# A change to a kernel

A Trainium2 kernel in Tile. Each change is traced through the code before it is run; then its result is given, and at the end why.

## The inputs

From the reference program:

~~~python
D_MODEL = 1024
BATCH = 1
SEQ = 512
DEPTH = 1
H_A = 8
DK_A = 64
DV_A = 64
W_A = H_A * DV_A
CONV_K = 4
CHUNK = 64
H_B = 8
DH_B = 64
W_B = H_B * DH_B
HI = 8
DI = 64
TOPK_MAX = 256
Q_BLOCK = 128
ROT_DIM = DH_B // 4
ROPE_THETA = 500000.0
D_FF = 2816
PLE_DIM = 256
EPS = 1e-6
MIX_SIZES = (W_A, W_A, W_A, W_A, H_A, H_A,
             W_B, W_B, W_B, HI * DI, DI, HI,
             D_MODEL, D_MODEL)
MIX_COLS = sum(MIX_SIZES)
kernel_name = "hybrid_gdn_dsa_macaron_layer"
_drawn_inputs = setup_inputs
def setup_inputs(seed: int = 0) -> dict:
    key = jax.random.key(seed)
    ks = iter(jax.random.split(key, 40))
    f32 = jnp.float32
    L, D = DEPTH, D_MODEL
    def nrm(shape, fan_in):
        return jax.random.normal(next(ks), shape, f32) * (fan_in ** -0.5)
    def gain(shape):
        return 1.0 + 0.02 * jax.random.normal(next(ks), shape, f32)
    x = jax.random.normal(next(ks), (BATCH, SEQ, D), f32)
    p = jax.random.normal(next(ks), (DEPTH, BATCH, SEQ, PLE_DIM), f32)
    a_log = jnp.log(jax.random.uniform(next(ks), (L, H_A), f32, 1.0, 16.0))
    dt = jnp.exp(jax.random.uniform(next(ks), (L, H_A), f32, math.log(0.001), math.log(0.1)))
    dt_bias = dt + jnp.log(-jnp.expm1(-dt))
    return {
        "x": x,
        "p": p,
        "ffn1_norm_pre": gain((L, D)),
        "ffn1_norm_post": gain((L, D)),
        "ffn1_w_in": nrm((L, D, 2 * D_FF), D),
        "ffn1_w_out": nrm((L, D_FF, D), D_FF),
        "mix_norm_pre": gain((L, D)),
        "mix_norm_post": gain((L, D)),
        "mix_w_in": nrm((L, D, MIX_COLS), D),
        "conv_w": nrm((L, CONV_K, 3 * W_A), CONV_K),
        "a_log": a_log,
        "dt_bias": dt_bias,
        "dn_norm_g": gain((L, DV_A)),
        "idx_k_norm_g": gain((L, DI)),
        "w_br_a": nrm((L, W_A, D), W_A),
        "w_br_b": nrm((L, W_B, D), W_B),
        "mix_w_out": nrm((L, D, D), D),
        "ffn2_norm_pre": gain((L, D)),
        "ffn2_norm_post": gain((L, D)),
        "ffn2_w_in": nrm((L, D, 2 * D_FF), D),
        "ffn2_w_out": nrm((L, D_FF, D), D_FF),
        "ple_norm_pre": gain((L, D)),
        "ple_norm_post": gain((L, D)),
        "ple_w_gate": nrm((L, D, D), D),
        "ple_w_proj": nrm((L, PLE_DIM, D), PLE_DIM),
    }
def setup_inputs(seed=0):
    import zlib
    import numpy as np
    out = dict(_drawn_inputs(seed))
    spreads = {}
    factors = {'ffn1_norm_post': 3.006,
     'mix_norm_post': 4.682,
     'dn_norm_g': 16.342,
     'idx_k_norm_g': 30.776,
     'ffn2_norm_pre': 22.813,
     'ffn2_norm_post': 35.961,
     'ple_norm_pre': 32.154,
     'ple_norm_post': 23.688}
    for name, (base, spread) in spreads.items():
        noise = np.random.default_rng([zlib.crc32(name.encode()), seed]).standard_normal(out[name].shape)
        drawn = base * np.exp(spread * noise) if base else spread * noise
        out[name] = __import__('jax').numpy.asarray(drawn.astype(out[name].dtype))
    for name, factor in factors.items():
        out[name] = (out[name] * factor).astype(out[name].dtype)
    return out
~~~

## The kernel

This version passes the check below. Parts that the changes do not touch are left out, as marked.

~~~python
from contextlib import ExitStack
import concourse.bass as bass
import concourse.tile as tile
from concourse import mybir
from concourse._compat import with_exitstack
F32 = mybir.dt.float32
F32R = mybir.dt.float32r
AF = mybir.ActivationFunctionType
ALU = mybir.AluOpType
AX = mybir.AxisListType
PSUM = bass.MemoryType.PSUM
DRAM = bass.MemoryType.DRAM
T = 512
D = 1024
KT = 8
FT = 22
EPS = 1e-6
BIG = 1e30
FILL = -3.3e38
TAKEN = -3.4e38
C_ID, C_TRI, C_CB, C_COS, C_SIN = 0, 128, 256, 384, 416
C_N = 448
P_CONV, P_ALOG, P_DT, P_DN, P_IK = 0, 48, 56, 64, 128
P_N = 192
G_F1, G_MIX, G_F2, G_PLE = 0, 2, 4, 6
@with_exitstack
def layer_kernel(ctx, tc, x, pT, wf1, wo1, wfm, wsm, wtm, wbr, wout, wf2, wo2, wgate, wproj,
                 gains, consts, params, out, dbg=None):
    nc = tc.nc
    V, A, G, PE, SY = nc.vector, nc.scalar, nc.gpsimd, nc.tensor, nc.sync
    cp = ctx.enter_context(tc.tile_pool(name="cp", bufs=1))
    wp = ctx.enter_context(tc.tile_pool(name="wp", bufs=3))
    up = ctx.enter_context(tc.tile_pool(name="up", bufs=1))
    sp = ctx.enter_context(tc.tile_pool(name="sp", bufs=2))
    hp = ctx.enter_context(tc.tile_pool(name="hp", bufs=1))
    dp = ctx.enter_context(tc.tile_pool(name="dp", bufs=1, space=DRAM))
    pp_ = ctx.enter_context(tc.tile_pool(name="psum", bufs=4, space=PSUM))
# ... lines 38 to 40 left out
    def pool(name, side="left"):
        return tc.tile_pool(name=name, bufs=1, reuse_waits="tile", side=side)
    def mmp(name="mm"):
        return pp_.tile([128, 512], F32, name=name, tag="mm")
    def axp(name="ax"):
        return pp_.tile([128, 512], F32, name=name, tag="ax")
    def dump(name, ap):
        if dbg is not None and name in dbg:
            SY.dma_start(dbg[name], ap)
    cst = cp.tile([128, C_N], F32, name="cst")
    prm = cp.tile([128, P_N], F32, name="prm")
    ident = cst[:, C_ID:C_ID + 128]
# ... lines 53 to 56 left out
    ones = cp.tile([128, 128], F32, name="ones")
    V.memset(ones, 1.0)
    mhalf = cp.tile([128, 32], F32, name="mhalf")
    V.memset(mhalf, -0.5)
    def rsqrt(out_, in_, n, inner=None):
        e = mhalf[:, :n]
        if inner:
            e = e.rearrange("p (a b) -> p a b", b=inner)
        G.tensor_tensor(out_, in_, e, op=ALU.pow)
    def gain_row(i):
        return bass.AP(tensor=gains.tensor, offset=gains.offset + i * D, ap=[[0, 128], [1, D]])
    def wchunk(src, n=1024, dst=None):
        raw = wp.tile([128, 1024], F32, name="raw", tag="raw", bufs=2)
        SY.dma_start(raw[:, :n], src)
        if dst is None:
            hi = wp.tile([128, 1024], F32R, name="whi", tag="whi", bufs=3)
            lo = wp.tile([128, 1024], F32R, name="wlo", tag="wlo", bufs=3)
        else:
            hi, lo = dst
        A.copy(hi[:, :n], raw[:, :n])
        V.tensor_sub(lo[:, :n], raw[:, :n], hi[:, :n].bitcast(F32))
        return hi, lo
    def mm3(ps, l, r, start, stop):
        PE.matmul(ps, l[0], r[0], start=start, stop=False)
        PE.matmul(ps, l[0], r[1], start=False, stop=False)
        PE.matmul(ps, l[1], r[0], start=False, stop=stop)
    def cols(pair, a, b):
        return pair[0][:, a:b], pair[1][:, a:b]
    def tr(dst, src, n=128):
        PE.transpose(dst, src, ident[:n, :n])
    SEG = (slice(0, 256), slice(256, 512))
    ALL = slice(0, T)
    def new_u():
        return (up.tile([128, KT, T], F32R, name="uhi"), up.tile([128, KT, T], F32R, name="ulo"))
    def u_at(u, k, n):
        return u[0][:, k, n], u[1][:, k, n]
    def inv_rms(ss, half):
        ms = sp.tile([128, 1], F32, name="ms", bufs=4)
        f = 4.0 if half else 1.0
        V.tensor_scalar(ms, ss, f / D, f * EPS, op0=ALU.mult, op1=ALU.add)
        r = sp.tile([128, 1], F32, name="rinv", bufs=4)
        rsqrt(r, ms, 1)
        return r
    def make_u(tt, h, gn, u, t):
        hs = sp.tile([128, 1], F32, name="hs", bufs=4)
# ... lines 102 to 104 left out
        tk = slice(tt * 128, tt * 128 + 128)
# ... lines 106 to 114 left out
    def out_proj(nj, load, lhs, order1, order2, held, half, ys, gp, finish, evac=None, lead=0):
        sums = [sp.tile([128, 2], F32, name=f"sums{tt}", bufs=1) for tt in range(4)]
        junk = env.tail.tile([128, T], F32, name="junk")
        def part(ps, tt, w, j, start, stop):
            tk = slice(tt * 128, tt * 128 + 128)
            for i in range(2):
                mm3(ps, lhs(2 * j + i, tk), cols(w, i * 512, i * 512 + 512), start and i == 0, stop and i == 1)
        def done(tt, ch, ps):
            c = slice(ch * 512, ch * 512 + 512)
            src = ps
            if evac is not None:
                src = evac(tt, c, ps)
            A.activation(junk, src, AF.Square, accum_out=sums[tt][:, ch:ch + 1])
            V.tensor_tensor(ys[tt][:, c], src, gp[:, c], op=ALU.mult)
        def close(tt):
            ss = sp.tile([128, 1], F32, name="ss", bufs=4)
            V.tensor_tensor(ss, sums[tt][:, 0:1], sums[tt][:, 1:2], op=ALU.add)
            finish(tt, inv_rms(ss, half))
# ... lines 133 to 153 left out
    def start_tiles(tiles, u):
        for si, n in enumerate(SEG):
            for i, (w, r, ev) in enumerate(tiles):
                ps = (mmp if si == 0 else axp)("p0")
                for k in range(KT):
                    mm3(ps[:r, n], cols(w, k * r, (k + 1) * r), u_at(u, k, n), k == 0, k == KT - 1)
                ev(n, ps)
    def sandwich_tail(h, ys, gn, u):
        def finish(tt, r):
            V.scalar_tensor_tensor(h[:, tt, :], ys[tt], r, h[:, tt, :], op0=ALU.mult, op1=ALU.add)
            make_u(tt, h, gn, u, ys[tt])
        return finish
    def start_weights(fp, wf):
        for i in range(4):
            dst = None
            if i >= 2:
                dst = (fp.tile([128, 1024], F32R, name=f"xh{i}", tag=f"hid{10 + 2 * i}"),
                       fp.tile([128, 1024], F32R, name=f"xl{i}", tag=f"hid{11 + 2 * i}"))
            yield wchunk(wf[i], dst=dst)
    def ffn(fp, wf, wo, h, u, gi, gn_i, first):
# ... lines 174 to 176 left out
        def ev(f, part):
            def run(n, ps):
                if part == 0:
                    t = g[f] = sp.tile([128, T], F32, name="gt", tag="t512", bufs=2)
                    A.activation(t[:, n], ps[:, n], AF.Silu)
                else:
                    t = g[f]
                    V.tensor_tensor(t[:, n], ps[:, n], t[:, n], op=ALU.mult)
                    A.copy(hid[f][:, 0, n], t[:, n])
                    V.tensor_sub(hid[f][:, 1, n], t[:, n], hid[f][:, 0, n].bitcast(F32))
            return run
        def hid_tile(f):
            return fp.tile([128, 2, T], F32R, name=f"hid{f}")
# ... lines 190 to 199 left out
        gp = fp.tile([128, D], F32, name="gp")
        gn = fp.tile([128, D], F32, name="gn")
        A.dma_start(gp, gain_row(gi))
        A.dma_start(gn, gain_row(gn_i))
        ys = [fp.tile([128, D], F32, name=f"ys{tt}") for tt in range(4)]
        u2 = new_u()
        def load(ch, j, a):
            dst = None
            if a is not None and a < 3:
                dst = [fp.tile([128, 1024], F32R, name=f"xo{a}{i}", tag=f"hid{2 * a + i}") for i in range(2)]
            return wchunk(wo[ch, j], dst=dst)
# ... lines 211 to 214 left out
    hdram = dp.tile([128, 4, D], F32, name="hdram")
    gd = dp.tile([16, 128, T], F32, name="gd")
    ybd = dp.tile([128, KT, T], F32, name="ybd")
    dgd = dp.tile([4, 32, 32, 32], F32, name="dgd")
    zd = dp.tile([4, 32, 32, 32], F32, name="zd")
    rowd = dp.tile([2, 4, 8, 128], F32, name="rowd")
    h = hp.tile([128, 4, D], F32, name="h", tag="hz")
    with pool("f1") as fp:
        gn = fp.tile([128, D], F32, name="gn")
        xt = [fp.tile([128, D], F32, name=f"ys{i}") for i in range(2)]
        grow = fp.tile([128, D], F32, name="grow", tag="hid20")
# ... lines 226 to 231 left out
        for tt in range(2, 4):
# ... lines 233 to 242 left out
        for tt in range(4):
            make_u(tt, h, gn, u, xt[tt % 2])
        u = ffn(fp, wf1, wo1, h, u, G_F1 + 1, G_MIX, first)
        for tt in range(4):
            SY.dma_start(hdram[:, tt, :], h[:, tt, :])
    dump("h1", hdram)
    with pool("mx") as mx:
        mix_pool = ExitStack()
        mp = mix_pool.enter_context(pool("mixp"))
        sm = mp.tile([128, 4, 88], F32, name="sm")
        def fm_mm(ps, w):
            for k in range(KT):
                mm3(ps, cols(w, k * 128, (k + 1) * 128), u_at(u, k, ALL), k == 0, k == KT - 1)
        def conv_mm(j):
            w = wchunk(wfm[j])
            ps = mmp("pc")
            fm_mm(ps, w)
            y = sp.tile([128, T], F32, name="cy", tag="t512", bufs=2)
            cw = prm[:, P_CONV + 4 * j:P_CONV + 4 * j + 4]
            A.activation(y, ps, AF.Copy, scale=cw[:, 3:4])
            for i in (2, 1, 0):
                d = 3 - i
                V.scalar_tensor_tensor(y[:, d:], ps[:, :T - d], cw[:, i:i + 1], y[:, d:], op0=ALU.mult, op1=ALU.add)
            if j < 8:
                dst = (qT, kT)[j // 4][:, j % 4, :]
            else:
                dst = mx.tile([128, T], F32, name="vfm", tag="gst", bufs=2)
            A.activation(dst, y, AF.Silu)
            return dst
        def conv_tr(j, dst):
            pr = j % 4
            pt = axp("pct")
            for c in range(4):
                tr(pt[:, c * 128:c * 128 + 128], dst[:, c * 128:c * 128 + 128])
            pt = pt.rearrange("p (c h d) -> p c h d", h=2, d=64)
            hs = slice(2 * pr, 2 * pr + 2)
            def by_head(a):
                return a[:, :, hs][:, :, :, None].to_broadcast([128, 4, 2, 64])
            def tok(a):
                return a[:, :, pr * 128:pr * 128 + 128].rearrange("p c (h d) -> p c h d", d=64)
            if j < 8:
                sq = mx.tile([128, T], F32, name="sq", tag="grl", bufs=2).rearrange("p (c h d) -> p c h d", h=2, d=64)
                A.activation(sq, pt, AF.Square)
                V.tensor_reduce((ssq, ssk)[j // 4][:, :, hs], sq, axis=AX.X, op=ALU.add)
            if j >= 8:
                V.tensor_tensor(tok(vbt), pt, by_head(rkb), op=ALU.mult)
            elif j >= 4:
                V.tensor_tensor(tok(kd), pt, by_head(ex[:, 2]), op=ALU.mult)
        def gate_ev(j):
            t = mx.tile([128, T], F32, name="gst", bufs=2)
            def run(n, ps):
                A.activation(t[:, n], ps[:, n], AF.Tanh, scale=0.5)
                if n.stop == T:
                    SY.dma_start(gd[j], t)
            return run
        def gate_tile(j):
            w = wchunk(wfm[12 + j])
            pg = mmp("pg")
            fm_mm(pg, w)
            gate_ev(j)(ALL, pg)
        def gate_load(j):
            t = mx.tile([128, T], F32, name="grl", bufs=2)
            SY.dma_start(t, gd[j])
            return t
        def tm_group(g, evac, after=None):
            for ch in range(2):
                w = [wchunk(wtm[4 * g + 2 * ch + i]) for i in range(2)]
                for tt in range(4):
                    tk = slice(tt * 128, tt * 128 + 128)
                    ps = mmp("ptm")
                    for k in range(KT):
                        c = (k % 4) * 256
                        mm3(ps[:, :256], u_at(u, k, tk), cols(w[k // 4], c, c + 256), k == 0, k == KT - 1)
                    evac(tt, slice(ch * 256, ch * 256 + 256), ps[:, :256])
                    if after is not None:
                        after()
        sx = [mp.tile([128, 2, 1024], F32R, name="sx0", tag="kT"), mp.tile([128, 2, 1024], F32R, name="sx1", tag="kd")]
        sx = [None, None] + [(t[:, 0], t[:, 1]) for t in sx]
        smT = sp.tile([128, T], F32, name="smT", tag="t512", bufs=2)
        start_tiles([(wchunk(wsm, 704, dst=sx[0]), 88, lambda n, ps: A.copy(smT[:88, n], ps[:88, n]))] +
                    [(wchunk(wfm[12 + j], dst=sx[i + 1]), 128, gate_ev(j)) for i, j in enumerate((8, 9, 10))], u)
        kT = mp.tile([128, 4, T], F32, name="kT")
        kd = mp.tile([128, 4, T], F32, name="kd")
        vbt = mp.tile([128, 4, T], F32, name="vbt")
        att_pool, dsa_pool, gdn_pool = ExitStack(), ExitStack(), ExitStack()
        tp = att_pool.enter_context(pool("att", "right"))
        ap = dsa_pool.enter_context(pool("dsa"))
        qT = mp.tile([128, 4, T], F32, name="qT", tag="qT")
        pst = axp("psmt")
        for tt in range(4):
# ... lines 333 to 335 left out
        def rope(x, hd):
            xv = x.rearrange("p t (h d) -> p t h d", d=64)
            a, b = xv[:, :, :, 0:8], xv[:, :, :, 8:16]
            cb = cos[:, :, None, :].to_broadcast([128, 4, hd, 8])
            sb = sin[:, :, None, :].to_broadcast([128, 4, hd, 8])
            t = [ap.tile([128, 4, hd, 8], F32, name=f"rp{i}", tag=f"rp{i}_{hd}", bufs=1) for i in range(4)]
            V.tensor_tensor(t[0], a, cb, op=ALU.mult)
            V.tensor_tensor(t[1], b, sb, op=ALU.mult)
            V.tensor_tensor(t[2], b, cb, op=ALU.mult)
            V.tensor_tensor(t[3], a, sb, op=ALU.mult)
            V.tensor_tensor(a, t[0], t[1], op=ALU.subtract)
            V.tensor_tensor(b, t[2], t[3], op=ALU.add)
        hz = hp.tile([128, 2, 4, T], F32, name="hz")
        qbT, kbT = hz[:, 0], hz[:, 1]
        ki = ap.tile([128, 4, 128], F32, name="ki")
        kiT = ap.tile([128, T], F32, name="kiT")
        wq = ap.tile([128, 4, 8], F32, name="wq")
        V.tensor_scalar(wq, sm[:, :, 80:88], 8.0 ** -0.5, None, op0=ALU.mult)
        ks = sm[:, :, 16:80]
        ksq = ap.tile([128, 4, 64], F32, name="ksq", bufs=1)
        A.activation(ksq, ks, AF.Square)
        kss = sp.tile([128, 4], F32, name="kss", bufs=1)
        V.tensor_reduce(kss, ksq, axis=AX.X, op=ALU.add)
        V.tensor_scalar(kss, kss, 1.0 / 64, EPS, op0=ALU.mult, op1=ALU.add)
        rki = sp.tile([128, 4], F32, name="rki", bufs=1)
# ... lines 361 to 366 left out
        def tm_to_fm(src, dst):
            for pr in range(4):
                pt = axp("ptr")
                for tt in range(4):
                    tr(pt[:, tt * 128:(tt + 1) * 128], src[:, tt, pr * 128:(pr + 1) * 128])
                A.copy(dst[:, pr, :], pt)
        def group_rope(g, f, tag, dst, after=None):
            x = ap.tile([128, 4, T], F32, name=f"tm{g}", tag=tag)
            tm_group(g, lambda tt, c, ps: A.activation(x[:, tt, c], ps, AF.Copy, scale=f), after)
            rope(x, 8)
            tm_to_fm(x, dst)
        qiT = ap.tile([128, 4, T], F32, name="qiT", tag="qi")
        group_rope(0, 0.125, "tmA", qiT)
        pki = axp("pki")
        for tt in range(4):
# ... lines 382 to 384 left out
        for tt in range(1, 4):
            S = 128 * (tt + 1)
            sc = tp.tile([128, S], F32, name=f"sc{tt}")
            for hd in range(8):
# ... lines 389 to 392 left out
                rl = tp.tile([128, T], F32, name="rl", tag="at", bufs=3)
# ... lines 394 to 405 left out
        def drip(n):
            for _ in range(min(n, len(rounds))):
                tt, r = rounds.pop(0)
                sc = works[tt - 1]
                m8 = sp.tile([128, 8], F32, name="m8", bufs=3)
                V.max(m8, sc)
                V.match_replace(sc, m8, sc, TAKEN)
                if r == 15:
                    V.tensor_scalar(sc, sc, TAKEN, BIG, op0=ALU.not_equal, op1=ALU.mult)
        def g32(name):
            return mp.tile([128, 4, 8], F32, name=name)
        def bc64(ap_):
            return ap_[:, :, None].to_broadcast([128, 8, 64])
        def v64(ap_):
            return ap_.rearrange("p (h d) -> p h d", d=64)
        xa, ax_, e, s_, s2, acc, g_, beta = [g32(n) for n in ("xa", "axx", "ee", "ss", "s2", "sacc", "gg", "beta")]
# ... lines 422 to 424 left out
        V.tensor_scalar(s_, e, 2.0, None, op0=ALU.add)
        V.reciprocal(s_, s_)
        V.tensor_tensor(s_, s_, e, op=ALU.mult)
        V.tensor_tensor(s2, s_, s_, op=ALU.mult)
# ... lines 429 to 432 left out
        V.scalar_tensor_tensor(acc, acc, 2.0, s_, op0=ALU.mult, op1=ALU.mult)
        V.scalar_tensor_tensor(acc, xa, 0.0, acc, op0=ALU.max, op1=ALU.add)
        eal = mp.tile([128, 8], F32, name="eal")
        A.activation(eal, prm[:, P_ALOG:P_ALOG + 8], AF.Exp)
        V.scalar_tensor_tensor(g_, acc, -1.0, eal[:, None, :].to_broadcast([128, 4, 8]),
                               op0=ALU.mult, op1=ALU.mult)
        A.activation(beta, sm[:, :, 8:16], AF.Exp, scale=-1.0)
        V.tensor_scalar(beta, beta, 1.0, None, op0=ALU.add)
        V.reciprocal(beta, beta)
        pgc = axp("pgc")
        PE.matmul(pgc[:, 0:32], tri, g_.rearrange("p a b -> p (a b)"), start=True, stop=True)
        PE.matmul(pgc[:, 32:64], ones, g_.rearrange("p a b -> p (a b)"), start=True, stop=True)
        gcs = mp.tile([128, 3, 4, 8], F32, name="gcs")
        A.copy(gcs[:, 0], pgc[:, 0:32].rearrange("p (a b) -> p a b", b=8))
        A.copy(gcs[:, 1], pgc[:, 32:64].rearrange("p (a b) -> p a b", b=8))
        V.tensor_tensor(gcs[:, 2], gcs[:, 1], gcs[:, 0], op=ALU.subtract)
        ex = mp.tile([128, 3, 4, 8], F32, name="ex")
        A.activation(ex, gcs, AF.Exp)
        ngc = g32("ngc")
        V.tensor_scalar(ngc, gcs[:, 0], -1.0, None, op0=ALU.mult)
        dump("gg", g_)
        group_rope(1, -0.125, "tmC", qbT, lambda: drip(1))
        group_rope(2, 1.0, "tmA", kbT, lambda: drip(1))
        vb = tp.tile([128, 4, T], F32, name="vb")
        tm_group(3, lambda tt, c, ps: A.activation(vb[:, tt, c], ps, AF.Copy), lambda: drip(1))
        dsa_pool.close()
        for j in range(11, 14):
            gate_tile(j)
            drip(4)
        ssq, ssk, rq, rk, s8, s82, rkb, sbt = [g32(n) for n in ("ssq", "ssk", "rq", "rk", "s8", "s82", "rkb", "sbt")]
        rows = mp.tile([128, 2, 4, 8], F32, name="rows")
        late = []
        for j in list(range(4, 8)) + list(range(4)) + list(range(8, 12)):
            drip(1)
            late.append((j, conv_mm(j)))
            if j != 4:
                conv_tr(*late.pop(0))
            if j == 0:
                V.tensor_scalar(ssk, ssk, EPS, None, op0=ALU.add)
                rsqrt(rk, ssk, 32, 8)
            if j == 2:
                tc.keep_in_program_order(V.tensor_tensor(rkb, rk, beta, op=ALU.mult))
                V.tensor_copy(rows[:, 0], gcs[:, 0])
                V.tensor_tensor(rows[:, 1], rkb, rk, op=ALU.mult)
                V.scalar_tensor_tensor(sbt, rows[:, 1], -1.0, ex[:, 0], op0=ALU.mult, op1=ALU.mult)
            if j == 8:
                V.tensor_scalar(ssq, ssq, EPS, None, op0=ALU.add)
                rsqrt(rq, ssq, 32, 8)
            if j == 10:
                tc.keep_in_program_order(V.tensor_scalar(s8, rq, 0.125, None, op0=ALU.mult))
                V.tensor_tensor(s82, s8, s8, op=ALU.mult)
        drip(99)
        for j in range(14, 16):
            gate_tile(j)
        prow = axp("prow")
        tr(prow[:64, 0:128], rows.rearrange("p s a b -> p (s a b)"))
        rowT = mp.tile([128, 128], F32, name="rowT")
        A.copy(rowT[:64], prow[:64, 0:128])
        SY.dma_start(rowd.rearrange("s a b t -> (s a b) t"), rowT[:64])
        gp = gdn_pool.enter_context(pool("gdn"))
        BT = gp.tile([128, 32, 128], F32, name="BT")
        KQs = gp.tile([128, 32, 128], F32, name="KQs")
        def chunk_blocks():
            for c in range(4):
                tk = slice(c * 128, c * 128 + 128)
                us = slice(8 * c, 8 * c + 8)
                kbr = mx.tile([128, 4, 128], F32, name="kbr", tag="grl", bufs=2)
                for hh in range(2):
                    SY.dma_start(kbr[64 * hh:64 * hh + 64], rowd[1, c, hh::2][None].to_broadcast([64, 4, 128]))
                V.tensor_tensor(kbr, kT[:, :, tk], kbr, op=ALU.mult)
                for h4 in range(2):
                    DT = sp.tile([128, 4, 128], F32, name="DT", tag="t512", bufs=2)
                    SY.dma_start(DT, rowd[0, c, 4 * h4:4 * h4 + 4][None].to_broadcast([128, 4, 128]))
                    G.affine_select(DT, DT, pattern=[[0, 4], [1, 128]], compare_op=ALU.is_ge, fill=-BIG,
                                    base=0, channel_multiplier=-1)
                    V.tensor_tensor(DT, DT, gcs[:, 0, c, 4 * h4:4 * h4 + 4][:, :, None].to_broadcast([128, 4, 128]),
                                    op=ALU.subtract)
                    A.activation(DT, DT, AF.Exp)
                    pA = [mmp("pA") for _ in range(2)]
                    for i2 in range(2):
                        pr = 2 * h4 + i2
                        for hh in range(2):
                            hb = slice(64 * hh, 64 * hh + 64)
                            PE.matmul(pA[hh][:, i2 * 128:i2 * 128 + 128], kT[hb, pr, tk], kbr[hb, pr, :],
                                      start=True, stop=True)
                            PE.matmul(pA[hh][:, 256 + i2 * 128:384 + i2 * 128], kT[hb, pr, tk], qT[hb, pr, tk],
                                      start=True, stop=True)
                    for hh in range(2):
                        u0 = 8 * c + 4 * h4 + hh
                        d2 = DT[:, hh::2, :]
                        for dst, o in ((BT, 0), (KQs, 256)):
                            V.tensor_tensor(dst[:, u0:u0 + 3:2, :], pA[hh][:, o:o + 256].rearrange("p (a b) -> p a b", b=128),
                                            d2, op=ALU.mult)
                    yield
                for b in range(4):
                    bs = slice(32 * b, 32 * b + 32)
                    SY.dma_start(dgd[b, us].rearrange("u j i -> j u i"), BT[bs, us, bs])
        blocks = chunk_blocks()
        ob_hi = mx.tile([128, 4, T], F32R, name="ob_hi", tag="oa")
        ob_lo = mx.tile([128, 4, T], F32R, name="ob_lo", tag="ol")
        units = [(tt, 2 * p + i) for p in range(4) for tt in (3, 0, 2, 1) for i in range(2)]
        ats, pts, pos = {}, {}, {}
        def att_soft(i):
            tt, hd = units[i]
            S = 128 * (tt + 1)
            b, pr = 64 * (hd % 2), hd // 2
            pa = axp("pat")
            PE.matmul(pa[:, :S], qbT[b:b + 64, pr, tt * 128:tt * 128 + 128], kbT[b:b + 64, pr, :S],
                      start=True, stop=True)
            at = tp.tile([128, T], F32, name="at", bufs=3)
            nm = sp.tile([128, 1], F32, name="nm", bufs=4)
            V.tensor_tensor_reduce(at[:, :S], pa[:, :S], bias[tt], 1.0, BIG, ALU.add, ALU.min, nm)
            sm1 = sp.tile([128, 1], F32, name="sm1", bufs=4)
            A.activation(at[:, :S], at[:, :S], AF.Exp, bias=nm, scale=-1.0, accum_out=sm1)
            rs = sp.tile([128, 1], F32, name="rs", bufs=4)
            V.reciprocal(rs, sm1)
            dg = tp.tile([128, 128], F32, name="dg", bufs=3)
            V.tensor_scalar(dg, ident, rs, None, op0=ALU.mult)
            ats[i] = at, dg
        def att_tr(i):
            tt, hd = units[i]
            S = 128 * (tt + 1)
            at, dg = ats.pop(i)
            ppt = axp("ppt")
            for s_ in range(tt + 1):
                PE.matmul(ppt[:, s_ * 128:(s_ + 1) * 128], at[:, s_ * 128:(s_ + 1) * 128], dg, start=True, stop=True)
            pt = tp.tile([128, T], F32, name="pt", bufs=2)
            (A.copy if hd % 4 else V.tensor_copy)(pt[:, :S], ppt[:, :S])
            pts[i] = pt
        def att_pv(i):
            tt, hd = units[i]
            tk = slice(tt * 128, tt * 128 + 128)
            b, pr = 64 * (hd % 2), hd // 2
            if hd % 2 == 0:
                pos[0] = mmp("pob")
            po, pt = pos[0], pts.pop(i)
            for s_ in range(tt + 1):
                PE.matmul(po[b:b + 64, 0:128], vb[:, s_, hd * 64:(hd + 1) * 64],
                          pt[:, s_ * 128:(s_ + 1) * 128], start=s_ == 0, stop=s_ == tt)
            if hd % 2 == 1:
                A.activation(ob_hi[:, pr, tk], po[:, 0:128], AF.Copy, scale=0.5)
                V.scalar_tensor_tensor(ob_lo[:, pr, tk], po[:, 0:128], 0.5, ob_hi[:, pr, tk].bitcast(F32),
                                       op0=ALU.mult, op1=ALU.subtract)
        for i in range(len(units) + 3):
            if i < len(units):
                att_soft(i)
            if i >= 4 and i % 3 == 1:
                next(blocks, None)
            if i == 1:
                conv_tr(*late.pop())
            if 0 <= i - 2 < len(units):
                att_tr(i - 2)
            if 0 <= i - 3 < len(units):
                att_pv(i - 3)
        dump("obT", ob_hi.bitcast(F32))
        for _ in blocks:
            pass
        att_pool.close()
        gp2 = gdn_pool.enter_context(pool("gdn2", "right"))
        def g2(name, shape=(128, T)):
            return gp2.tile(list(shape), F32, name=name, tag="g2", bufs=8)
        def g4(name, shape=(128, 32, 32)):
            return gp2.tile(list(shape), F32, name=name, tag="g4", bufs=2)
        hz = hp.tile([128, 4, 32, 32], F32, name="hz2", tag="hz")
        Dg, Zt = hz[:, 0], hz[:, 1]
        SY.dma_start(Dg, dgd.rearrange("b u j i -> (b u) j i"))
        V.memset(Zt, 0.0)
        V.memset(Zt.rearrange("p a b -> p (a b)")[:, 0:1024:33], 1.0)
        ztmp = gp2.tile([128, 256], F32, name="ztmp")
        for j in range(31):
            n, m = j + 1, 31 - j
            tv = ztmp[:, 0:n * m].rearrange("p (a b) -> p a b", b=m)
            V.tensor_tensor(tv, Zt[:, 0:n, j:j + 1].to_broadcast([128, n, m]),
                            Dg[:, j:j + 1, j + 1:32].to_broadcast([128, n, m]), op=ALU.mult)
            V.tensor_tensor(Zt[:, 0:n, j + 1:32], Zt[:, 0:n, j + 1:32], tv, op=ALU.subtract)
        for m2 in range(4):
            wb = wchunk(wbr[m2])
            for mi in range(2):
                m = 2 * m2 + mi
                py = mmp("pyb")
                for k in range(4):
                    c = mi * 512 + k * 128
                    mm3(py, cols(wb, c, c + 128), (ob_hi[:, k, :], ob_lo[:, k, :]), k == 0, k == 3)
                t = gate_load(8 + m)
                y = mx.tile([128, T], F32, name="yb", tag="gst", bufs=2)
                V.scalar_tensor_tensor(y, t, 1.0, py, op0=ALU.add, op1=ALU.mult)
                SY.dma_start(ybd[:, m, :], y)
        oah = mx.tile([128, 4, 4, 128], F32R, name="oah", tag="oa")
        zst = mx.tile([128, 4, T], F32, name="zst", tag="ol")
        zs = [zst[:, tt] for tt in range(4)]
        oaT = zst.rearrange("p c (k t) -> p c k t", t=128)
        tm_group(4, lambda tt, c_, ps: A.activation(zs[tt][:, c_], ps, AF.Silu))
        for tt in range(4):
            G.tensor_tensor(v64(zs[tt]), v64(zs[tt]),
                            prm[:, None, P_DN:P_DN + 64].to_broadcast([128, 8, 64]), op=ALU.mult)
        SY.dma_start(zd.rearrange("b u c i -> (b u) c i"), Zt)
        Z = hp.tile([128, 32, 128], F32, name="Z", tag="hz")
        G.memset(Z, 0.0)
        ZC = g4("ZC")
        for b in range(4):
            SY.dma_start(ZC[32 * b:32 * b + 32], zd[b].rearrange("u c i -> c u i"))
        for b in range(4):
            bs = slice(32 * b, 32 * b + 32)
            SY.dma_start(Z[bs, :, bs], zd[b].rearrange("u c i -> c u i"))
        XC = g4("XC")
        V.transpose(XC.rearrange("p a b -> p (a b)"), ZC.rearrange("p a b -> p (a b)"))
        Sb = [sp.tile([128, 4, 128], F32, name=f"S{i}", tag="t512", bufs=2) for i in range(2)]
# ... lines 640 to 642 left out
        def levels(c):
            us = slice(8 * c, 8 * c + 8)
            pw = axp("pw")
            for i in range(8):
                u_ = 8 * c + i
                for p0 in (0, 64):
                    PE.matmul(pw[p0 + 32:p0 + 64, i * 32:i * 32 + 32], BT[p0:p0 + 32, u_, p0 + 32:p0 + 64],
                              XC[p0:p0 + 32, u_, :], start=True, stop=True, tile_position=(p0, p0 + 32))
            yield
            WN = g2("WN", (128, 2, 8, 32))
            W, NX = WN[:, 0], WN[:, 1]
            for p0 in (32, 96):
                A.copy(W[p0:p0 + 32], pw[p0:p0 + 32, 0:256].rearrange("p (a b) -> p a b", b=32))
            pdx = axp("pdx")
            for i in range(8):
                u_ = 8 * c + i
                for p0 in (32, 96):
                    PE.matmul(pdx[p0:p0 + 32, i * 32:i * 32 + 32], ZC[p0:p0 + 32, u_, :], W[p0:p0 + 32, i, :],
                              start=True, stop=True, tile_position=(p0, p0))
            yield
            XW = g2("XW", (128, 8, 64))
            X11 = XW[0:64]
            V.memset(X11[0:32, :, 32:64], 0.0)
            V.tensor_copy(X11[0:32, :, 0:32], XC[0:32, us, :])
            V.tensor_copy(X11[32:64, :, 32:64], XC[32:64, us, :])
            V.tensor_scalar(X11[32:64, :, 0:32], pdx[32:64, 0:256].rearrange("p (a b) -> p a b", b=32), -1.0, None, op0=ALU.mult)
# ... lines 669 to 684 left out
        def chain(c):
            tk = slice(c * 128, c * 128 + 128)
            S0, S1 = Sb[c % 2], Sb[(c + 1) % 2]
            KQ = KQs[:, 8 * c:8 * c + 8]
# ... lines 689 to 735 left out
            fa = sp.tile([128, 8], F32, name="fa", bufs=2)
# ... lines 737 to 741 left out
        def finish_b(c):
            o, fa = os_[c]
            tc.keep_in_program_order(V.tensor_tensor(fa, fa, s8[:, c, :], op=ALU.mult))
            V.tensor_tensor(v64(o), v64(o), bc64(fa), op=ALU.mult)
            V.tensor_tensor(o, o, zs[c], op=ALU.mult)
        def finish_c(c):
            o, _ = os_[c]
            pot = axp("pot")
            for pr in range(4):
                t = PE.transpose(pot[:, pr * 128:pr * 128 + 128], o[:, pr * 128:pr * 128 + 128], ident)
                if pr == 0:
                    tc.keep_in_program_order(t)
            pot = pot.rearrange("p (a b) -> p a b", b=128)
            A.activation(oah[:, c], pot, AF.Copy, scale=0.5)
            V.tensor_scalar(oaT[:, c], pot, 0.5, None, op0=ALU.mult)
        steps = [levels(c) for c in range(4)]
        for _ in range(4):
# ... lines 759 to 772 left out
        with pool("tail") as tl:
            env.tail = tl
            mgh = tl.tile([128, KT, T], F32R, name="mgh")
            mgl = tl.tile([128, KT, T], F32R, name="mgl")
            gpt = tl.tile([128, D], F32, name="gp")
            gnt = tl.tile([128, D], F32, name="gn")
            ys = [tl.tile([128, D], F32, name=f"ys{tt}") for tt in range(2)]
            oal = tl.tile([128, 4, 4, 128], F32R, name="oal")
            ys += [tl.tile([128, D], F32, name=f"ys{tt}") for tt in range(2, 4)]
            for c in range(4):
                V.tensor_sub(oal[:, c], oaT[:, c], oah[:, c].bitcast(F32))
            h = hp.tile([128, 4, D], F32, name="h2", tag="hz")
            for tt in range(4):
                SY.dma_start(h[:, tt, :], hdram[:, tt, :])
            for m2 in range(4):
                wb = wchunk(wbr[4 + m2])
                for mi in range(2):
# ... lines 790 to 795 left out
                    ybm = mx.tile([128, T], F32, name="ybm", tag="gst", bufs=2)
# ... lines 797 to 805 left out
            xo = {0: [tl.tile([128, 1024], F32R, name=f"xo{i}") for i in range(2)],
                  1: [tl.tile([128, 1024], F32R, name=f"xp{i}") for i in range(2)]}
# ... lines 808 to 815 left out
    with pool("pl") as pp:
        env.tail = pp
        wg = [(pp.tile([128, 1024], F32R, name=f"wgh{i}"), pp.tile([128, 1024], F32R, name=f"wgl{i}"))
              for i in range(7)]
        pt_ = [t.rearrange("p (k t) -> p k t", t=T) for t in wchunk(pT)]
        gp = pp.tile([128, D], F32, name="gp")
        A.dma_start(gp, gain_row(G_PLE + 1))
        proj = [pp.tile([128, D], F32, name=f"pj{tt}") for tt in range(4)]
        ys = [pp.tile([128, D], F32, name=f"ys{tt}") for tt in range(4)]
# ... lines 825 to 832 left out
        def load(ch, j, a):
            return wchunk(wgate[ch, j], dst=wg[1 + j] if ch == 0 else wg[3 + j] if j >= 2 else None)
        def sig_mul(tt, c, ps):
            A.activation(ys[tt][:, c], ps, AF.Tanh, scale=0.5)
            V.scalar_tensor_tensor(proj[tt][:, c], ys[tt][:, c], 1.0, proj[tt][:, c], op0=ALU.add, op1=ALU.mult)
            return proj[tt][:, c]
        def finish(tt, r):
            for c in (slice(0, 512), slice(512, 1024)):
                V.scalar_tensor_tensor(h[:, tt, c], ys[tt][:, c], r, h[:, tt, c], op0=ALU.mult, op1=ALU.add)
                SY.dma_start(out[tt][:, c], h[:, tt, c])
        out_proj(4, load, lambda k, tk: u_at(u, k, tk), list(range(4)), list(range(4)), 4, False, ys, gp, finish,
                 evac=sig_mul, lead=2)
_G = ["ffn1_norm_pre", "ffn1_norm_post", "mix_norm_pre", "mix_norm_post",
      "ffn2_norm_pre", "ffn2_norm_post", "ple_norm_pre", "ple_norm_post"]
_ARGS = ["x", "pT", "wf1", "wo1", "wfm", "wsm", "wtm", "wbr", "wout", "wf2", "wo2", "wgate", "wproj",
# ... lines 848 to 856 left out
    def fm(w):
        k, n = w.shape
        return w.reshape(k // 128, 128, n // 128, 128).transpose(2, 1, 0, 3).reshape(n // 128, 128, k)
    def ffn_in(w):
        g, u = fm(w[:, :2816]), fm(w[:, 2816:])
        return np.stack([g, u], axis=1).reshape(44, 128, 1024)
    out = {}
    def tm(w):
        k, n = w.shape
        return w.reshape(k // 256, 2, 128, 2, 512).transpose(3, 0, 2, 1, 4).reshape(2, k // 256, 128, 1024)
# ... lines 867 to 883 left out
    pr = np.zeros((128, P_N), np.float32)
# ... lines 885 to 898 left out
    for at, f in ((C_COS, np.cos), (C_SIN, np.sin)):
# ... lines 900 to 902 left out
def kernel(**inputs):
    import numpy as np
    import concourse.bacc as bacc
    from concourse.bass_utils import run_bass_kernel_spmd
    nc = bacc.Bacc("TRN2", target_bir_lowering=False, num_devices=1)
    arrays = _layout(**inputs)
    args = [nc.dram_tensor(n, arrays[n].shape, F32, kind="ExternalInput").ap() for n in _ARGS]
    args.append(nc.dram_tensor("out", (4, 128, 1024), F32, kind="ExternalOutput").ap())
    with tile.TileContext(nc, schedule_with_timeline_sim=True) as tc:
        layer_kernel(tc, *args)
    r = run_bass_kernel_spmd(nc, [arrays], core_ids=[0])
    return np.asarray(r.results[0]["out"]).reshape(1, 512, 1024)
~~~

## The check

Each version is built for the chip and then run in the instruction-level simulator with its race detector on. The run must end, and the outputs must be finite and agree with the reference within bounds. A version can fail by a data race, a semaphore race, a deadlock, NaN or inf, wrong values, a read of memory that it has not written, or a refusal by the build. The simulator fills memory that was never written with NaN and refuses most reads of bytes that still belong to an earlier tile. Tile gives a tile its slot at its first write; tiles of one tag take their slots in the order in which the code first writes them, while other ready work may be reordered; a deadlock over slots is found when the kernel is built. The race detector takes semaphore waits and drains, with what follows from them, as order. Queue order serves between TensorE's matmuls and transposes, except in the row-tile case below; on another engine it does not order a compute instruction's write after an earlier compute instruction's read, whatever the distance. It also counts as data races, when nothing orders them, two engines on one PSUM bank and 32-partition quadrant, reads included; two matmuls from different row tiles of one tiling mode into one bank and quadrant; and two Pool instructions in which different Q7 cores both read or both write the same 16 partitions, the cores being counted from each operand's start partition. A wait on an engine's compute instruction covers its earlier compute instructions. Most reads of SBUF or PSUM bytes last written under another tensor's name are refused, padding included.

## Change 1, to the kernel above

~~~diff
--- before.py
+++ after.py
@@ -461,34 +461,6 @@
             drip(4)
         ssq, ssk, rq, rk, s8, s82, rkb, sbt = [g32(n) for n in ("ssq", "ssk", "rq", "rk", "s8", "s82", "rkb", "sbt")]
         rows = mp.tile([128, 2, 4, 8], F32, name="rows")
-        late = []
-        for j in list(range(4, 8)) + list(range(4)) + list(range(8, 12)):
-            drip(1)
-            late.append((j, conv_mm(j)))
-            if j != 4:
-                conv_tr(*late.pop(0))
-            if j == 0:
-                V.tensor_scalar(ssk, ssk, EPS, None, op0=ALU.add)
-                rsqrt(rk, ssk, 32, 8)
-            if j == 2:
-                tc.keep_in_program_order(V.tensor_tensor(rkb, rk, beta, op=ALU.mult))
-                V.tensor_copy(rows[:, 0], gcs[:, 0])
-                V.tensor_tensor(rows[:, 1], rkb, rk, op=ALU.mult)
-                V.scalar_tensor_tensor(sbt, rows[:, 1], -1.0, ex[:, 0], op0=ALU.mult, op1=ALU.mult)
-            if j == 8:
-                V.tensor_scalar(ssq, ssq, EPS, None, op0=ALU.add)
-                rsqrt(rq, ssq, 32, 8)
-            if j == 10:
-                tc.keep_in_program_order(V.tensor_scalar(s8, rq, 0.125, None, op0=ALU.mult))
-                V.tensor_tensor(s82, s8, s8, op=ALU.mult)
-        drip(99)
-        for j in range(14, 16):
-            gate_tile(j)
-        prow = axp("prow")
-        tr(prow[:64, 0:128], rows.rearrange("p s a b -> p (s a b)"))
-        rowT = mp.tile([128, 128], F32, name="rowT")
-        A.copy(rowT[:64], prow[:64, 0:128])
-        SY.dma_start(rowd.rearrange("s a b t -> (s a b) t"), rowT[:64])
         gp = gdn_pool.enter_context(pool("gdn"))
         BT = gp.tile([128, 32, 128], F32, name="BT")
         KQs = gp.tile([128, 32, 128], F32, name="KQs")
@@ -501,7 +473,7 @@
                     SY.dma_start(kbr[64 * hh:64 * hh + 64], rowd[1, c, hh::2][None].to_broadcast([64, 4, 128]))
                 V.tensor_tensor(kbr, kT[:, :, tk], kbr, op=ALU.mult)
                 for h4 in range(2):
-                    DT = sp.tile([128, 4, 128], F32, name="DT", tag="t512", bufs=2)
+                    DT = tp.tile([128, 4, 128], F32, name="DT", tag="at", bufs=3)
                     SY.dma_start(DT, rowd[0, c, 4 * h4:4 * h4 + 4][None].to_broadcast([128, 4, 128]))
                     G.affine_select(DT, DT, pattern=[[0, 4], [1, 128]], compare_op=ALU.is_ge, fill=-BIG,
                                     base=0, channel_multiplier=-1)
@@ -528,10 +500,41 @@
                     bs = slice(32 * b, 32 * b + 32)
                     SY.dma_start(dgd[b, us].rearrange("u j i -> j u i"), BT[bs, us, bs])
         blocks = chunk_blocks()
-        ob_hi = mx.tile([128, 4, T], F32R, name="ob_hi", tag="oa")
-        ob_lo = mx.tile([128, 4, T], F32R, name="ob_lo", tag="ol")
+        ztmp = gp.tile([128, 256], F32, name="ztmp")
+        late = []
+        for j in list(range(4, 8)) + list(range(4)) + list(range(8, 12)):
+            drip(1)
+            late.append((j, conv_mm(j)))
+            if j != 4:
+                conv_tr(*late.pop(0))
+            if j == 0:
+                V.tensor_scalar(ssk, ssk, EPS, None, op0=ALU.add)
+                rsqrt(rk, ssk, 32, 8)
+            if j == 2:
+                tc.keep_in_program_order(V.tensor_tensor(rkb, rk, beta, op=ALU.mult))
+                V.tensor_copy(rows[:, 0], gcs[:, 0])
+                V.tensor_tensor(rows[:, 1], rkb, rk, op=ALU.mult)
+                V.scalar_tensor_tensor(sbt, rows[:, 1], -1.0, ex[:, 0], op0=ALU.mult, op1=ALU.mult)
+                prow = axp("prow")
+                tr(prow[:64, 0:128], rows.rearrange("p s a b -> p (s a b)"))
+                rowT = mp.tile([128, 128], F32, name="rowT")
+                A.copy(rowT[:64], prow[:64, 0:128])
+                SY.dma_start(rowd.rearrange("s a b t -> (s a b) t"), rowT[:64])
+            if j >= 9:
+                next(blocks)
+            if j == 8:
+                V.tensor_scalar(ssq, ssq, EPS, None, op0=ALU.add)
+                rsqrt(rq, ssq, 32, 8)
+            if j == 10:
+                tc.keep_in_program_order(V.tensor_scalar(s8, rq, 0.125, None, op0=ALU.mult))
+                V.tensor_tensor(s82, s8, s8, op=ALU.mult)
+        drip(99)
+        for j in range(14, 16):
+            gate_tile(j)
+            next(blocks)
+        obt = mx.tile([128, 4, T], F32, name="obt", tag="oa")
         units = [(tt, 2 * p + i) for p in range(4) for tt in (3, 0, 2, 1) for i in range(2)]
-        ats, pts, pos = {}, {}, {}
+        ats, pts, pos, rss = {}, {}, {}, {}
         def att_soft(i):
             tt, hd = units[i]
             S = 128 * (tt + 1)
@@ -544,67 +547,78 @@
             V.tensor_tensor_reduce(at[:, :S], pa[:, :S], bias[tt], 1.0, BIG, ALU.add, ALU.min, nm)
             sm1 = sp.tile([128, 1], F32, name="sm1", bufs=4)
             A.activation(at[:, :S], at[:, :S], AF.Exp, bias=nm, scale=-1.0, accum_out=sm1)
-            rs = sp.tile([128, 1], F32, name="rs", bufs=4)
+            rs = sp.tile([128, 1], F32, name="rs", bufs=6)
             V.reciprocal(rs, sm1)
-            dg = tp.tile([128, 128], F32, name="dg", bufs=3)
-            V.tensor_scalar(dg, ident, rs, None, op0=ALU.mult)
-            ats[i] = at, dg
+            ats[i] = at
+            rss[i] = rs
         def att_tr(i):
             tt, hd = units[i]
             S = 128 * (tt + 1)
-            at, dg = ats.pop(i)
+            at = ats.pop(i)
             ppt = axp("ppt")
             for s_ in range(tt + 1):
-                PE.matmul(ppt[:, s_ * 128:(s_ + 1) * 128], at[:, s_ * 128:(s_ + 1) * 128], dg, start=True, stop=True)
+                tr(ppt[:, s_ * 128:(s_ + 1) * 128], at[:, s_ * 128:(s_ + 1) * 128])
             pt = tp.tile([128, T], F32, name="pt", bufs=2)
             (A.copy if hd % 4 else V.tensor_copy)(pt[:, :S], ppt[:, :S])
             pts[i] = pt
         def att_pv(i):
             tt, hd = units[i]
-            tk = slice(tt * 128, tt * 128 + 128)
-            b, pr = 64 * (hd % 2), hd // 2
             if hd % 2 == 0:
                 pos[0] = mmp("pob")
             po, pt = pos[0], pts.pop(i)
+            c = slice(64 * (hd % 2), 64 * (hd % 2) + 64)
             for s_ in range(tt + 1):
-                PE.matmul(po[b:b + 64, 0:128], vb[:, s_, hd * 64:(hd + 1) * 64],
-                          pt[:, s_ * 128:(s_ + 1) * 128], start=s_ == 0, stop=s_ == tt)
-            if hd % 2 == 1:
-                A.activation(ob_hi[:, pr, tk], po[:, 0:128], AF.Copy, scale=0.5)
-                V.scalar_tensor_tensor(ob_lo[:, pr, tk], po[:, 0:128], 0.5, ob_hi[:, pr, tk].bitcast(F32),
-                                       op0=ALU.mult, op1=ALU.subtract)
+                PE.matmul(po[:, c], pt[:, s_ * 128:(s_ + 1) * 128], vb[:, s_, hd * 64:(hd + 1) * 64],
+                          start=s_ == 0, stop=s_ == tt)
+            A.activation(obt[:, tt, hd * 64:hd * 64 + 64], po[:, c], AF.Copy, scale=rss.pop(i))
+        def solve():
+            dz = mx.tile([128, 2, 32, 32], F32, name="dz", tag="ol")
+            Dg, Zt = dz[:, 0], dz[:, 1]
+            SY.dma_start(Dg, dgd.rearrange("b u j i -> (b u) j i"))
+            V.memset(Zt, 0.0)
+            V.memset(Zt.rearrange("p a b -> p (a b)")[:, 0:1024:33], 1.0)
+            for j in range(31):
+                n, m = j + 1, 31 - j
+                tv = ztmp[:, 0:n * m].rearrange("p (a b) -> p a b", b=m)
+                V.tensor_tensor(tv, Zt[:, 0:n, j:j + 1].to_broadcast([128, n, m]),
+                                Dg[:, j:j + 1, j + 1:32].to_broadcast([128, n, m]), op=ALU.mult)
+                V.tensor_tensor(Zt[:, 0:n, j + 1:32], Zt[:, 0:n, j + 1:32], tv, op=ALU.subtract)
+            SY.dma_start(zd.rearrange("b u c i -> (b u) c i"), Zt)
+            ZC, XC, Z = Dg, Zt, BT
+            for b in range(4):
+                SY.dma_start(ZC[32 * b:32 * b + 32], zd[b].rearrange("u c i -> c u i"))
+            for b in range(4):
+                bs = slice(32 * b, 32 * b + 32)
+                SY.dma_start(Z[bs, :, bs], zd[b].rearrange("u c i -> c u i"))
+            V.transpose(XC.rearrange("p a b -> p (a b)"), ZC.rearrange("p a b -> p (a b)"))
+            return ZC, XC, Z
         for i in range(len(units) + 3):
             if i < len(units):
                 att_soft(i)
-            if i >= 4 and i % 3 == 1:
+            if i in (2, 4, 6):
                 next(blocks, None)
+            if i == 7:
+                ZC, XC, Z = solve()
             if i == 1:
                 conv_tr(*late.pop())
             if 0 <= i - 2 < len(units):
                 att_tr(i - 2)
             if 0 <= i - 3 < len(units):
                 att_pv(i - 3)
-        dump("obT", ob_hi.bitcast(F32))
-        for _ in blocks:
-            pass
+        ob = hp.tile([128, 2, 4, T], F32R, name="ob", tag="hz")
+        ob_hi, ob_lo = ob[:, 0], ob[:, 1]
+        for tt in range(4):
+            tk = slice(tt * 128, tt * 128 + 128)
+            pt = axp("pobt")
+            for pr in range(4):
+                tr(pt[:, pr * 128:pr * 128 + 128], obt[:, tt, pr * 128:pr * 128 + 128])
+            pt = pt.rearrange("p (a b) -> p a b", b=128)
+            A.activation(ob_hi[:, :, tk], pt, AF.Copy, scale=0.5)
+            V.scalar_tensor_tensor(ob_lo[:, :, tk], pt, 0.5, ob_hi[:, :, tk].bitcast(F32), op0=ALU.mult, op1=ALU.subtract)
         att_pool.close()
         gp2 = gdn_pool.enter_context(pool("gdn2", "right"))
         def g2(name, shape=(128, T)):
             return gp2.tile(list(shape), F32, name=name, tag="g2", bufs=8)
-        def g4(name, shape=(128, 32, 32)):
-            return gp2.tile(list(shape), F32, name=name, tag="g4", bufs=2)
-        hz = hp.tile([128, 4, 32, 32], F32, name="hz2", tag="hz")
-        Dg, Zt = hz[:, 0], hz[:, 1]
-        SY.dma_start(Dg, dgd.rearrange("b u j i -> (b u) j i"))
-        V.memset(Zt, 0.0)
-        V.memset(Zt.rearrange("p a b -> p (a b)")[:, 0:1024:33], 1.0)
-        ztmp = gp2.tile([128, 256], F32, name="ztmp")
-        for j in range(31):
-            n, m = j + 1, 31 - j
-            tv = ztmp[:, 0:n * m].rearrange("p (a b) -> p a b", b=m)
-            V.tensor_tensor(tv, Zt[:, 0:n, j:j + 1].to_broadcast([128, n, m]),
-                            Dg[:, j:j + 1, j + 1:32].to_broadcast([128, n, m]), op=ALU.mult)
-            V.tensor_tensor(Zt[:, 0:n, j + 1:32], Zt[:, 0:n, j + 1:32], tv, op=ALU.subtract)
         for m2 in range(4):
             wb = wchunk(wbr[m2])
             for mi in range(2):
@@ -618,24 +632,13 @@
                 V.scalar_tensor_tensor(y, t, 1.0, py, op0=ALU.add, op1=ALU.mult)
                 SY.dma_start(ybd[:, m, :], y)
         oah = mx.tile([128, 4, 4, 128], F32R, name="oah", tag="oa")
-        zst = mx.tile([128, 4, T], F32, name="zst", tag="ol")
-        zs = [zst[:, tt] for tt in range(4)]
-        oaT = zst.rearrange("p c (k t) -> p c k t", t=128)
+        zo = hp.tile([128, 2, 4, T], F32, name="zo", tag="hz")
+        zs = [zo[:, 0, tt] for tt in range(4)]
+        oaT = zo[:, 1].rearrange("p c (k t) -> p c k t", t=128)
         tm_group(4, lambda tt, c_, ps: A.activation(zs[tt][:, c_], ps, AF.Silu))
         for tt in range(4):
             G.tensor_tensor(v64(zs[tt]), v64(zs[tt]),
                             prm[:, None, P_DN:P_DN + 64].to_broadcast([128, 8, 64]), op=ALU.mult)
-        SY.dma_start(zd.rearrange("b u c i -> (b u) c i"), Zt)
-        Z = hp.tile([128, 32, 128], F32, name="Z", tag="hz")
-        G.memset(Z, 0.0)
-        ZC = g4("ZC")
-        for b in range(4):
-            SY.dma_start(ZC[32 * b:32 * b + 32], zd[b].rearrange("u c i -> c u i"))
-        for b in range(4):
-            bs = slice(32 * b, 32 * b + 32)
-            SY.dma_start(Z[bs, :, bs], zd[b].rearrange("u c i -> c u i"))
-        XC = g4("XC")
-        V.transpose(XC.rearrange("p a b -> p (a b)"), ZC.rearrange("p a b -> p (a b)"))
         Sb = [sp.tile([128, 4, 128], F32, name=f"S{i}", tag="t512", bufs=2) for i in range(2)]
         for t in Sb:
             G.memset(t, 0.0)
~~~

### Trace

1. The diff in order.
   - The conv loop, gates 14 and 15, and the `prow`/`rowT`/`rowd` block move below `chunk_blocks`. Pool `gdn` now opens before them.
   - `DT` moves from `sp` tag `t512` to `tp` tag `at`, bufs 3.
   - `ztmp` moves to `gp`.
   - The `rowd` write moves to j == 2. `next(blocks)` is added at j >= 9 and after each of the two gates.
   - `obt` (F32, tag `oa`) replaces `ob_hi`/`ob_lo` in `mx`.
   - `dg` goes away. `rs` gets bufs 6 and is applied as the scale at evacuation. `att_tr` becomes a transpose, and `att_pv` swaps its operands, so tokens land on partitions.
   - `solve()` takes `dz` (tag `ol`) and sets `ZC, XC, Z = Dg, Zt, BT`. The memset of `Z` goes away.
   - The unit loop advances `blocks` at i 2, 4, 6 and solves at i 7. The draining `for _ in blocks` is removed.
   - `ob` and `zo` take tag `hz`. `g4` and `hz2` are removed.

2. Moved row block. At j == 2 `rows[:, 0]` is written from `gcs` and `rows[:, 1]` from `rkb` and `rk`. `rk` was formed at j == 0, after `conv_tr` of 7 had been popped, so `ssk` is full. The transpose fills `prow[:64]`, `rowT[:64]` copies it, and the DMA writes all of `rowd` (64 rows of 128). The first `blocks` step comes at j == 9, so `rowd` has its writer first. This closes.

3. Inputs of the blocks at j == 9. `kT` is filled by j 4 to 7 and `qT` by j 0 to 3, because `conv_mm` writes `dst` directly. Both are traced before j == 8. `BT` and `KQs` come from `gp`, which is already open. `rowT` comes from `mp` while `gdn` stands above it, and `g32` tiles were likewise taken from `mp` while `dsa` was open. Its address is assigned by the allocator, and the printed lines show no conflict.

4. `DT` in tag `at`. It is 4 × 128 × 4 = 2048 bytes, equal to `at` and `rl`. Each `DT` ends within its own generator step. Attention keeps `at` i, i-1 and i-2: at i = 4, `att_soft(4)` takes a slot while units 2 and 3 are live, which makes three. Then the block step asks for two slots in sequence (one `DT` per step).
   Could that deadlock? `DT` at i = 4 needs a slot from among units 2, 3 and 4, and the oldest is unit 2. Its reader `att_tr(2)` is traced later in that same trip, after the `next(blocks)`. The slot therefore waits for transposes coming later in program order. The order of first writes within the tag is at(2), at(3), at(4), `DT`, at(5). `att_tr(2)` needs `at(2)`, an `ax` bank and a `pt` slot. None of those waits on `DT`: the `DT` step takes `mm` banks through `pA`, and its matmuls need `kT`, `kbr` and `qT` rather than `DT`. The `pA` banks are held until the multiply by `DT`, two of the four `mm` banks. `att_pv(1)` asks for no new bank, and `att_pv(2)` comes after `att_tr(2)`. In the code the `pA` matmuls stand ahead of `att_tr(2)`, but they do not wait on `DT`.
   On VectorE, the multiply by `DT` waits for `DT`, and the transposes do not need VectorE ahead of it, unless the `pt` copy for hd % 4 == 0 sits behind it. That copy releases the `ppt` bank, not `at(2)`. Ready work may be reordered, so no cycle follows.

5. Attention arithmetic. `tr(ppt, at)` gives keys on partitions. `PE.matmul(po[:, c], pt, vb)` contracts 128 keys and gives [128 queries, 64]. The even head uses columns 0:64 and the odd head 64:128 of one bank.
   Does the odd head's `start` damage the even head? Per the Trainium skill's PSUM page, `first_mm` clears the bits of the whole bank and not the data. The even group has already stopped, so its data stay. The ScalarE read of the even half against the odd matmuls is the same bank, and Tile serializes same-bank pairs of two engines. Deferring `rs` is exact algebra. `rs` is live across three trips, against 6 slots. This closes.

6. `obt` to `ob`. `obt[:, tt, pr*128...]` holds heads 2pr and 2pr+1. Its transpose puts them on partitions 0:64 and 64:128, which is the layout the former `b` offset gave. `ob` is 2·4·512·4 = 16384 bytes, the size of tag `hz`. It is first written after the last read of `qbT` and `kbT`. `zo` is first written after the `py` matmuls have read `ob`, and `h2` after `oal` has read `oaT`. This closes.

7. `Z = BT` without a memset. The blocks below the diagonal must be zero. `affine_select` keeps t - p >= 0 and fills -1e30 elsewhere, so `Exp` gives 0 there and the product in `BT` is 0. The diagonal blocks are overwritten from `zd` after the `dgd` DMAs read them. The upper blocks are source for `levels`. The lines that write `Z` there are left out, so that place stays open.

8. Who writes all of `dgd` before `solve()` reads it? The writer is `SY.dma_start(dgd[b, us]...)`. It stands at the indentation of `for h4`, after both yields of a chunk. The generator has 4 × 2 = 8 yields:
   - next 1 stops at c0 h4 0;
   - next 2 stops at c0 h4 1;
   - next 3 issues `dgd` for c0 and stops at c1 h4 0;
   - next 5 issues c1, and next 7 issues c2;
   - next 8 stops at c3 h4 1.
   The DMAs for c3, `us` = 24:32, would run only in a ninth call.

9. Count of calls. The list of j ends 8, 9, 10, 11, so `if j >= 9` fires three times. Gates 14 and 15 add two, making 5. `i in (2, 4, 6)` adds three, making 8. At i == 7, `solve()` runs. `for _ in blocks: pass` has been deleted, and no other `next` is printed. Dropping the generator runs nothing past its yield. So `dgd[0:4, 24:32]` has no writer anywhere.

10. The reader: `SY.dma_start(Dg, dgd.rearrange("b u j i -> (b u) j i"))` covers all 128 (b, u) rows. Rows 24 to 31 of each b, 32 partitions of `Dg`, come from DRAM bytes never written. `Zt` then multiplies by `Dg[:, 0:1, 1:32]` at j = 0, which would carry the NaN fill into `Zt`, `zd` and chunk 3's `Z`. This holds on every schedule. In the former code the drain loop supplied the ninth call.

11. Remaining places. The `Dg` slot is reused as `ZC` after `Zt` is done, under the same tile name `dz`, and Tile tracks it. The 2-byte-dtype rules do not apply, as everything is 4-byte. `ztmp` adds 1 KiB while `dg` and `g4` leave.

12. Weighing. The unwritten `dgd` quarter is certain and is met at the start of `solve`, before any open item in `levels`. The forecast is a read of memory never written. Reporting it as NaN instead is the nearest alternative.

Verdict before the run: it reads memory that it has not written, or goes out of bounds (chance of passing: 3 in 100).

### Result

The version produced NaN or inf.

~~~text
NonfiniteError: dgd_84 has 32768 nan elements, 25%
~~~

## Trying a fix

Steps 8 to 10 found this fault. In `dgd_84`, which holds 4 × 32 × 32 × 32 = 131072 elements, the 32768 NaN elements (25%) are `dgd[0:4, 24:32]`. The ninth resumption of `blocks` is missing before `solve()` reads them.

~~~diff
--- before.py
+++ after.py
@@ -599,4 +599,6 @@
                 next(blocks, None)
             if i == 7:
+                for _ in blocks:
+                    pass
                 ZC, XC, Z = solve()
             if i == 1:
~~~

Eight resumptions precede i == 7, so the loop issues the four `dgd` DMAs of chunk 3 and ends, before `solve()` reads `dgd` and overwrites the diagonal blocks of `BT`. It takes no new tile, so space and slot order stay as they were. The remaining risk is a fault hidden by the NaN, most likely where the left-out lines of `levels` or `chain` use `Z` as an alias of `BT`. That weighs less than the closed gap. Chance of passing: 85 in 100.

The patched version passed the check.

The run confirms the cause and shows no further fault in the simulator; the patched version was not run on a chip. The patch cures the fault: chunk 3's four `dgd` DMAs are now issued, and `Dg` reads what they wrote. It gives up no part of the change. Adding 7 to `(2, 4, 6)` would make the same ninth call.

## Why change 1 failed

The rule comes from the code: a generator runs nothing past the yield at which it last stopped, so eight calls leave whatever follows the eighth yield undone.

The passing kernel called `next` at i = 4, 7, ..., 34, eleven times. The ninth call, at i = 28, ended the generator before `Dg` was loaded. On a chip `Dg` would take stale DRAM bytes for chunk 3, so the solve would be wrong there too (not run).

The trace in hindsight. The forecast had the cause right; the report came as NaN in `dgd`, not as a refused read, and step 12 named that as the nearest alternative. Steps 8 and 9 decided it.

Step 10 is false where it says that in the former code "the drain loop supplied the ninth call". The unit loop did, and the drain loop found nothing left.

Step 7 is false for chunk 3: "overwritten from `zd` after the `dgd` DMAs read them". Those DMAs were never issued, as steps 8 and 9 then found.

Step 4 is false in two details. A block step asks for one `DT` slot, not "two slots in sequence". Its order of first writes leaves out the `DT` of i = 2, which falls between at(2) and at(3).

Step 5 is loose: "live across three trips". `rs` lasts from trip i to i + 3, four tiles at once, against 6 slots.

The pass of the patched version shows no build deadlock over `DT` and no fault in the simulator from `Z = BT`, which step 7 left open because lines of `levels` are left out.

To carry over. When a change reschedules a generator that issues instructions, count its yields against every `next` before the consumer, and check that code after the last yield still runs when a drain loop is deleted.
